# A change to a kernel

A Trainium2 kernel in Tile. Each change is traced through the code before it is run; then its result is given, and at the end why.

## The inputs

From the reference program:

~~~python
D_MODEL = 1024
BATCH = 1
SEQ = 128
DEPTH = 2
DEC_BATCH = 1
DEC_SEQ = 512
PAST_LEN = 256
GRID_W = 64
N_MIXERS = 3
N_ATTN = len(range(0, DEPTH, N_MIXERS))
N_REC = len(range(1, DEPTH, N_MIXERS))
N_FOUR = len(range(2, DEPTH, N_MIXERS))
ATTN_HEADS = 8
ATTN_DH = D_MODEL // ATTN_HEADS // 2
ATTN_DV = 2 * ATTN_DH
ROPE_THETA = 10000.0
Q_BLOCK = 128
REC_HEADS = 8
REC_DK = D_MODEL // REC_HEADS
REC_DV = D_MODEL // REC_HEADS
REC_CHUNK = 16
FOUR_GROUPS = 4
FOUR_DG = D_MODEL // FOUR_GROUPS
D_FF = ((8 * D_MODEL // 3 + 255) // 256) * 256
N_MOD = 6
EPS = 1e-6
kernel_name = 'hybrid_diffattn_hgrn2_fnet_prefix_dit_step'
F32 = jnp.float32
_drawn_inputs = setup_inputs
def setup_inputs(seed: int = 0) -> dict:
    key = jax.random.key(seed)
    ks = jax.random.split(key, 24)
    nrm = jax.random.normal
    d = D_MODEL
    return {
        'x_prompt': nrm(ks[0], (BATCH, SEQ, d), F32),
        'x_sample': nrm(ks[1], (DEC_BATCH, DEC_SEQ, d), F32),
        'cache_attn_k': nrm(ks[2], (DEC_BATCH, N_ATTN, PAST_LEN, ATTN_HEADS, 2, ATTN_DH), F32),
        'cache_attn_v': nrm(ks[3], (DEC_BATCH, N_ATTN, PAST_LEN, ATTN_HEADS, ATTN_DV), F32),
        'state_hgrn': 0.5 * nrm(ks[4], (DEC_BATCH, N_REC, 2, REC_HEADS, REC_DK, REC_DV), F32),
        'c': nrm(ks[5], (DEC_BATCH, d), F32),
        'c_ctx': nrm(ks[6], (d,), F32),
        'w_ada': nrm(ks[7], (DEPTH, d, N_MOD * d), F32) * d ** -0.5,
        'b_ada': 0.02 * nrm(ks[8], (DEPTH, N_MOD * d), F32),
        'g_norm_mix': 1.0 + 0.02 * nrm(ks[9], (DEPTH, d), F32),
        'g_norm_ffn': 1.0 + 0.02 * nrm(ks[10], (DEPTH, d), F32),
        'w_qkv_attn': nrm(ks[11], (N_ATTN, d, 3 * d), F32) * d ** -0.5,
        'lam_attn': 0.1 * nrm(ks[12], (N_ATTN, 4, ATTN_DH), F32),
        'g_subln_attn': 1.0 + 0.02 * nrm(ks[13], (N_ATTN, ATTN_DV), F32),
        'w_o_attn': nrm(ks[14], (N_ATTN, d, d), F32) * d ** -0.5,
        'w_in_rec': nrm(ks[15], (N_REC, d, 5 * d), F32) * d ** -0.5,
        'lb_logits_rec': 0.5 * nrm(ks[16], (2, DEPTH, REC_HEADS * REC_DK), F32),
        'g_out_rec': 1.0 + 0.02 * nrm(ks[17], (N_REC, REC_DV), F32),
        'w_o_rec': nrm(ks[18], (N_REC, d, d), F32) * d ** -0.5,
        'w_four': nrm(ks[19], (N_FOUR, d, d), F32) * d ** -0.5,
        'w_ffn_in': nrm(ks[20], (DEPTH, d, 2 * D_FF), F32) * d ** -0.5,
        'w_ffn_out': nrm(ks[21], (DEPTH, D_FF, d), F32) * D_FF ** -0.5,
        'g_final': 1.0 + 0.02 * nrm(ks[22], (d,), F32),
    }
def setup_inputs(seed=0):
    import zlib
    import numpy as np
    out = dict(_drawn_inputs(seed))
    spreads = {}
    factors = {'state_hgrn': 8.0,
     'g_norm_mix': 3.073,
     'g_norm_ffn': 3.06,
     'g_subln_attn': 4.652,
     'g_out_rec': 22.662,
     'g_final': 7.71,
     'cache_attn_k': 8.0,
     'cache_attn_v': 8.0}
    for name, (base, spread) in spreads.items():
        noise = np.random.default_rng([zlib.crc32(name.encode()), seed]).standard_normal(out[name].shape)
        drawn = base * np.exp(spread * noise) if base else spread * noise
        out[name] = jnp.asarray(drawn.astype(out[name].dtype))
    for name, factor in factors.items():
        out[name] = (out[name] * factor).astype(out[name].dtype)
    return out
~~~

## The kernel

This version passes the check below. Parts that the changes do not touch are left out, as marked.

~~~python
import math
from contextlib import ExitStack
from itertools import chain
import numpy as np
import concourse.bass as bass
import concourse.tile as tile
from concourse import mybir
from concourse.masks import make_identity
from concourse._compat import with_exitstack
F32 = mybir.dt.float32
F32R = mybir.dt.float32r
U8 = mybir.dt.uint8
AF = mybir.ActivationFunctionType
ALU = mybir.AluOpType
AX = mybir.AxisListType
PSUM = bass.MemoryType.PSUM
DRAM = bass.MemoryType.DRAM
P = 128
D = 1024
KT = D // P
NT = 5
TOK = NT * P
HTOK = TOK // 2
H = 8
DH = 64
NKV = 6
# ... lines 27 to 30 left out
LAM_INIT = 0.8 - 0.6 * math.exp(0.0)
FF_GROUPS = [(0, 8), (8, 15), (15, 22)]
@with_exitstack
def trunk_kernel(ctx: ExitStack, tc: tile.TileContext, I, O):
    nc = tc.nc
    cp = ctx.enter_context(tc.tile_pool(name="const", bufs=1))
    wp = ctx.enter_context(tc.tile_pool(name="weights", bufs=1))
    gp = ctx.enter_context(tc.tile_pool(name="acts", bufs=1))
    ps_now = {}
    def open_psum(sc, name, mm, tp):
        ps_now["pool"] = sc.enter_context(tc.tile_pool(name=name, bufs=1, space=PSUM, reuse_waits="tile"))
        ps_now["mm"], ps_now["tp"] = mm, tp
        return ps_now["pool"]
# ... lines 44 to 54 left out
    def matmul(*a, **k):
        in_order(nc.tensor.matmul(*a, **k))
    def transpose(*a, **k):
        in_order(nc.tensor.transpose(*a, **k))
    def mm_tile(shape, name):
        return ps_now["pool"].tile(shape, F32, name=name, tag="mm", bufs=ps_now["mm"])
    def tp_tile(shape, name):
        return ps_now["pool"].tile(shape, F32, name=name, tag="tp", bufs=ps_now["tp"])
    def xo_tile(name):
        return gp.tile([P, D], F32, name=name, tag="xo", bufs=5)
    ident = cp.tile([P, P], F32, name="ident")
    make_identity(nc, ident)
    mhalf = cp.tile([P, 8], F32, name="mhalf")
# ... lines 68 to 133 stand in the diff
            v = v.rearrange("p (a b) -> p a b", a=dims[0])
        elif len(dims) == 3:
            v = v.rearrange("p (a b c) -> p a b c", a=dims[0], b=dims[1])
        if len(dims) < 3:
            nc.sync.dma_start(out=v, in_=src)
        elif dims[0] <= dims[1]:
            for a in range(dims[0]):
                nc.sync.dma_start(out=v[:, a], in_=src[:, a])
        else:
            for b in range(dims[1]):
                nc.sync.dma_start(out=v[:, :, b], in_=src[:, :, b])
        return r[:, :n]
    def load_split(src, dims, lo_eng):
        r = load_raw(src, dims)
        n = r.shape[1]
        hi = wp.tile([P, 1024], F32R, name="wh", tag="wh", bufs=6)
        lo = wp.tile([P, 1024], F32R, name="wl", tag="wl", bufs=6)
# ... lines 151 to 164 stand in the diff
                matmul(
                    ps[32 * j : 32 * j + 32, :],
                    lhs,
                    r[:, 256 * j : 256 * j + 256],
                    start=(k == 0),
                    stop=(k == KT),
                )
            if k < KT:
# ... lines 173 to 178 stand in the diff
                    out=gdram[l, 0 if m == 2 else 1, :, 256 * j : 256 * j + 256], in_=R[32 * j : 32 * j + 2, :]
                )
        else:
            tp = tp_tile([P, 2 * P], "adatp")
            for i in range(2):
                transpose(tp[:, i * P : (i + 1) * P], R[:, i * P : (i + 1) * P], ident)
            w = {0: 0, 1: 1, 3: 2, 4: 3}[m]
            tv = tp.rearrange("p (i j c) -> p j i c", i=2, j=4)
            for g in range(2):
                dst = adaC[:, l, w, g, :].rearrange("p (j i) -> p j i", i=2)
# ... lines 189 to 195 stand in the diff
                        1.0,
                        vcol[:, o : o + KT].rearrange("p (j i) -> p j i", i=2),
# ... lines 198 to 217 stand in the diff
        return ss
    def sum_of(sq):
        if len(sq) > 1:
            nc.gpsimd.tensor_tensor(sq[1], sq[0], sq[1], ALU.add)
        return sq[-1]
    def region_tiles(pl):
        return (
# ... lines 225 to 293 stand in the diff
                QL = ap_.tile([P, 2, TOK], F32R, name="QL", tag="QL", bufs=2)
                V = ap_.tile([P, NKV + 1, 2, P], F32R, name="V", tag="V", bufs=2)
                heads[h] = (K, KP, QH, QL, V)
                def put_k(dst, src):
                    nc.scalar.activation(dst, src, AF.Copy)
                    nc.vector.tensor_tensor(dst[64:128], src[64:128], dst[64:128], ALU.subtract)
# ... lines 300 to 309 stand in the diff
                    n = 0
                    for k in range(KT):
                        wh, wl = (w[:, 384 * (k % 2) : 384 * (k % 2) + 384] for w in ch[k // 2])
                        for a, b in ((hT[0], wh), (hT[0], wl), (hT[1], wh)):
                            matmul(ps, a[:, k, ts_], b, start=(n == 0), stop=(n == 3 * KT - 1))
# ... lines 315 to 319 left out
                                ckd = ap_.tile([P, 2, 2, DH], F32, name="ckd", tag="ckd", bufs=2)
                                for dup in range(2):
                                    nc.sync.dma_start(out=ckd[:, :, dup, :], in_=ck[:, t, h])
                                cvr = ap_.tile([P, P], F32, name="cvr", tag="cvr", bufs=2)
# ... lines 324 to 336 left out
                        nkv_ = ap_.tile([P, 2 * P], F32, name="nkv", tag="nkv", bufs=1)
# ... lines 338 to 380 left out
            def scores(h, t):
                K, KP, QH, QL, V = heads[h]
# ... lines 383 to 387 left out
                rc = ap_.tile([P, 2], F32, name="rc", tag="rc", bufs=3)
                es = []
                for c in range(2):
                    S = psB.tile([P, 1024], F32, name="S", tag="S", bufs=2)
# ... lines 392 to 408 left out
            def turn(h, t, nkv, pd, rc, V):
                PH = ap_.tile([P, NKV, P], F32R, name="PH", tag="PH", bufs=1)
                PL = ap_.tile([P, NKV, P], F32R, name="PL", tag="PL", bufs=1)
                for c0 in range(0, nkv, 3):
                    m = min(3, nkv - c0)
                    tp = tp_tile([P, 3, P], "ptp")
                    for i in range(m):
                        transpose(tp[:, i, :], pd[:, (c0 + i) * P : (c0 + i + 1) * P], ident)
# ... lines 417 to 423 stand in the diff
                    vt = V[:, NKV if t == 0 else j].rearrange("p a d -> p (a d)")
                    for pp in (PH, PL):
                        matmul(ps, pp[:, j, :], vt, start=(n == 0), stop=(n == 2 * nkv - 1))
                        n += 1
                ol = ap_.tile([P, P], F32, name="ol", tag="ol", bufs=1)
                nc.scalar.activation(ol, ps[:, P:], AF.Copy)
                o = ap_.tile([P, P], F32, name="o", tag="o", bufs=2)
                nc.vector.tensor_tensor(o, ps[:, :P], ol, ALU.add)
# ... lines 432 to 480 stand in the diff
            psB = open_psum(sc, "psrec", 3, 1)
            wr = I["w_in_rec"][0].rearrange("(k p) (x h d) -> p k x h d", p=P, x=5, h=H)
            st = I["state_hgrn"][0, 0]
            heads = {}
            def view(X, off, *dims):
                return bass.AP(tensor=X.tensor, offset=X.offset + off, ap=[list(X.ap[0])] + [list(d) for d in dims])
            def project(h):
                CD = rp.tile([P, 2, TOK], F32, name="CD", tag="CD", bufs=2)
                Q2 = rp.tile([P, 2, TOK], F32, name="Q2", tag="Q2", bufs=2)
                F2 = rp.tile([P, 2, TOK], F32, name="F2", tag="F2", bufs=2)
                q = rp.tile([P, TOK], F32, name="q", tag="q", bufs=1)
                kd = rp.tile([P, TOK], F32, name="kd", tag="kd", bufs=1)
# ... lines 493 to 500 stand in the diff
                        hs = slice(half * HTOK, (half + 1) * HTOK)
                        n = 0
                        for k in range(KT):
                            if which == 2:
                                wh, wl = (w[:, P * k : P * k + P] for w in chb)
                            else:
                                c0 = 256 * (k % 4) + P * which
                                wh, wl = (w[:, c0 : c0 + P] for w in ch[k // 4])
# ... lines 509 to 517 left out
                        else:
# ... lines 519 to 522 left out
                            nc.vector.tensor_scalar(
                                view(CD, d * TOK + half * HTOK, [2, HTOK // 2], [1 + (1 - 2 * d) * TOK, 2]),
                                F2[:, d, hs].rearrange("p (a b) -> p a b", b=2),
                                -1.0,
                                1.0,
                                ALU.mult,
                                ALU.add,
                            )
# ... lines 531 to 537 stand in the diff
                    n = 0
                    for k in range(KT):
                        wh, wl = (w[:, 256 * (k % 4) : 256 * (k % 4) + 256] for w in cg[k // 4])
                        for a, b in ((hT[0], wh), (hT[0], wl), (hT[1], wh)):
                            matmul(ps, a[:, k, ts_], b, start=(n == 0), stop=(n == 3 * KT - 1))
                            n += 1
                        if k in (1, 3, 5):
                            yield
                    nc.scalar.activation(v[:, t], ps[:, :P], AF.Copy)
# ... lines 547 to 553 stand in the diff
                for t in range(NT):
                    ts_ = slice(t * P, (t + 1) * P)
                    matmul(pa[:, ts_], kd[:, ts_], q[:, ts_], start=True, stop=True)
                nc.scalar.activation(A.rearrange("p t s -> p (t s)"), pa[:, :TOK], AF.Copy)
                S = {}
# ... lines 559 to 648 left out
                pos = psB.tile([P, 1024], F32, name="po", tag="pa", bufs=2)
                for t in range(NT):
# ... lines 651 to 653 left out
                    if t:
                        matmul(o, Q2[:, 1, ts_], S[0, t], start=False, stop=False)
                        matmul(o, Q2[:, 0, ts_], S[1, t], start=False, stop=True)
                    po[t] = o
                    jk = rp.tile([P, P], F32, name="jk", tag="jk", bufs=1)
                    nc.scalar.activation(jk, o, AF.Square, accum_out=ss[:, t : t + 1])
# ... lines 660 to 686 stand in the diff
            def ha_tile():
# ... lines 688 to 736 stand in the diff
                hs = slice(half * HTOK, (half + 1) * HTOK)
                pss = []
                for u in range(2):
                    ps = mm_tile([P, HTOK], "psgu")
# ... lines 741 to 759 left out
            for gi, (f0, f1) in enumerate(FF_GROUPS):
                gT = region_tiles(reg_o)
                if gi == 0:
                    first = [ffn_chunks(f) for f in (0, 1)]
                    for half in range(2):
                        for f in range(2):
                            ffn_in(f, first[f], gT, f, half)
                for f in range(max(f0, 2), f1):
# ... lines 768 to 774 stand in the diff
                    if last and half == 1:
                        if l == 0:
                            nxt = region_tiles(reg_h)
                            def after(t):
                                nc.sync.dma_start(out=xdram[t], in_=xs[t])
                                norm_after(t, 1, 0, nxt)
                        else:
# ... lines 782 to 785 left out
                            def after(t):
                                yt = xr_tile()
                                sq = [
                                    row_sumsq(xs[t][:, 512 * i : 512 * i + 512], yt[:, 512 * i : 512 * i + 512])
                                    for i in range(2)
                                ]
                                rs = rstd_of(sum_of(sq), 1, 1.0 / D)
                                nc.vector.scalar_tensor_tensor(yt, xs[t], rs, gf, ALU.mult, ALU.mult)
# ... lines 794 to 821 stand in the diff
    inv = (10000.0 ** (-np.arange(16, dtype=np.float64) / 16)).astype(np.float32)
    ang = (pos[:, :, None] * inv).astype(np.float32).astype(np.float64)
    cos, sin = np.cos(ang), np.sin(ang)
    c = np.stack([cos, cos], 2).reshape(512, 64)
    s = np.stack([-sin, sin], 2).reshape(512, 64)
    sc = np.array([0.125, 1.0])
    cos_tab = (c[:, None, :] * sc[None, :, None]).astype(np.float32)
    sin_tab = np.repeat(s[:, None, :] * sc[None, :, None], 2, axis=1).astype(np.float32)
    cos_tab = cos_tab.reshape(4, P, 2, 64).transpose(1, 0, 2, 3)
    sin_tab = sin_tab.reshape(4, P, 4, 64).transpose(1, 0, 2, 3)
# ... lines 832 to 835 left out
        same = (i[:, None] // (2 * w)) == (i[None, :] // (2 * w))
# ... lines 837 to 854 left out
def kernel(**inputs):
# ... lines 856 to 858 left out
    arrays, I, O = {}, {}, {}
# ... lines 860 to 863 left out
        I[name] = nc.dram_tensor(name, a.shape, mybir.dt.from_np(a.dtype), kind="ExternalInput").ap()
    for name, shape in _OUTS.items():
        O[name] = nc.dram_tensor(name, shape, F32, kind="ExternalOutput").ap()
# ... lines 867 to 876 left out
~~~

## The check

Each version is built for the chip and then run in the instruction-level simulator with its race detector on. The run must end, and the outputs must be finite and agree with the reference within bounds. A version can fail by a data race, a semaphore race, a deadlock, NaN or inf, wrong values, a read of memory that it has not written, or a refusal by the build. The simulator fills memory that was never written with NaN and refuses most reads of bytes that still belong to an earlier tile. Tile gives a tile its slot at its first write; tiles of one tag take their slots in the order in which the code first writes them, while other ready work may be reordered; a deadlock over slots is found when the kernel is built. The race detector takes semaphore waits and drains, with what follows from them, as order. Queue order serves between TensorE's matmuls and transposes, except in the row-tile case below; on another engine it does not order a compute instruction's write after an earlier compute instruction's read, whatever the distance. It also counts as data races, when nothing orders them, two engines on one PSUM bank and 32-partition quadrant, reads included; two matmuls from different row tiles of one tiling mode into one bank and quadrant; and two Pool instructions in which different Q7 cores both read or both write the same 16 partitions, the cores being counted from each operand's start partition. A wait on an engine's compute instruction covers its earlier compute instructions. Most reads of SBUF or PSUM bytes last written under another tensor's name are refused, padding included.

## Change 1, to the kernel above

~~~diff
--- before.py
+++ after.py
@@ -68,66 +68,37 @@
     nc.gpsimd.memset(mhalf, -0.5)
     ones_r = cp.tile([1, 32], F32, name="ones_r")
     nc.vector.memset(ones_r, 1.0)
-    vrows = xo_tile("vrows")[:, :P]
-    nc.vector.memset(vrows, 0.0)
-    nc.sync.dma_start(out=vrows[0:8], in_=I["c_ctx"].rearrange("(k p) -> k p", p=P))
-    nc.sync.dma_start(out=vrows[8:16], in_=I["c"][0].rearrange("(k p) -> k p", p=P))
-    nc.sync.dma_start(out=vrows[16:32], in_=I["g_norm_mix"].rearrange("l (k p) -> (l k) p", p=P))
-    nc.sync.dma_start(out=vrows[32:48], in_=I["g_norm_ffn"].rearrange("l (k p) -> (l k) p", p=P))
-    nc.sync.dma_start(out=vrows[48:80], in_=I["lb_logits_rec"].rearrange("a l (k p) -> (a l k) p", p=P))
-    nc.sync.dma_start(out=vrows[80:81], in_=I["g_subln_attn"])
-    nc.sync.dma_start(out=vrows[81:82], in_=I["g_out_rec"])
-    lamx = xo_tile("lamx")
-    lamt = lamx[:, : 4 * DH].rearrange("p (a d) -> p a d", a=4)
-    nc.sync.dma_start(
-        out=lamt.rearrange("p a d -> p (a d)"),
-        in_=I["lam_attn"].rearrange("o a d -> o (a d)").to_broadcast([P, 4 * DH]),
-    )
+    sc0 = ExitStack()
+    psB0 = open_psum(sc0, "psattn", 2, 2)
+    crows = xo_tile("crows")[:, :P]
+    nc.vector.memset(crows, 0.0)
+    nc.sync.dma_start(out=crows[0:8], in_=I["c_ctx"].rearrange("(k p) -> k p", p=P))
+    nc.sync.dma_start(out=crows[8:16], in_=I["c"][0].rearrange("(k p) -> k p", p=P))
+    psc = tp_tile([P, P], "psc")
+    transpose(psc, crows, ident)
+    cT = cp.tile([P, KT, 32], F32, name="cT")
+    nc.vector.memset(cT, 0.0)
+    nc.scalar.activation(cT[:, :, 0:2], psc[:, 0:16].rearrange("p (g k) -> p k g", g=2), AF.Silu)
+    def spare_slots():
+        while True:
+            for tag, n in (("wr", 3), ("wh", 6), ("wl", 6)):
+                for _ in range(n):
+                    yield tag, n
     cosT = cp.tile([P, 4, 2, DH], F32, name="cosT")
     sinT = cp.tile([P, 4, 4, DH], F32, name="sinT")
     masks = cp.tile([P, 7, P], U8, name="masks")
-    sc0 = ExitStack()
-    psB0 = open_psum(sc0, "psattn", 2, 2)
-    psv = tp_tile([P, P], "psv")
-    transpose(psv, vrows, ident)
-    vcol = cp.tile([P, 82], F32, name="vcol")
-    nc.vector.tensor_copy(vcol, psv[:, :82])
-    cT = cp.tile([P, KT, 32], F32, name="cT")
-    nc.vector.memset(cT, 0.0)
-    nc.scalar.activation(cT[:, :, 0:2], vcol[:, 0:16].rearrange("p (g k) -> p k g", g=2), AF.Silu)
-    gsub = cp.tile([P, 1], F32, name="gsub")
-    nc.vector.tensor_scalar(gsub, vcol[:, 80:81], 1.0 - LAM_INIT, None, ALU.mult)
-    gout = vcol[:, 81:82]
-    lamp = lamx[:, 512 : 512 + 2 * DH].rearrange("p (a d) -> p a d", a=2)
-    lv = lamt.rearrange("p (a b) d -> p a b d", b=2)
-    nc.vector.tensor_tensor(lamp, lv[:, :, 0, :], lv[:, :, 1, :], ALU.mult)
-    lams = cp.tile([P, 2], F32, name="lams")
-    nc.vector.tensor_reduce(lams, lamp, AX.X, ALU.add)
-    nc.scalar.activation(lams, lams, AF.Exp)
-    nlam = cp.tile([P, 1], F32, name="nlam")
-    nc.vector.tensor_tensor(nlam, lams[:, 1:2], lams[:, 0:1], ALU.subtract)
-    nc.vector.tensor_scalar(nlam, nlam, LAM_INIT, None, ALU.subtract)
-    lbv = vcol[:, 48:80].rearrange("p (a l k) -> p a l k", a=2, l=2)
-    lbm = cp.tile([P, 2, KT], F32, name="lbm")
-    nc.vector.tensor_tensor(lbm, lbv[:, :, 0, :], lbv[:, :, 1, :], ALU.max)
-    lbe = cp.tile([P, 2, 2, KT], F32, name="lbe")
-    for l in range(2):
-        nc.vector.tensor_tensor(lbe[:, l], lbv[:, :, l, :], lbm, ALU.subtract)
-    nc.scalar.activation(lbe, lbe, AF.Exp)
-    nc.vector.tensor_tensor(lbm, lbe[:, 0], lbe[:, 1], ALU.add)
-    nc.vector.reciprocal(lbm, lbm)
-    for l in range(2):
-        nc.vector.tensor_tensor(lbe[:, l], lbe[:, l], lbm, ALU.mult)
-    lb = cp.tile([P, 2, KT], F32, name="lb")
-    nc.vector.tensor_tensor(lb, lbe[:, 0], lbe[:, 1], ALU.add)
-    nc.vector.tensor_tensor(lb, lb, lbe[:, 0], ALU.subtract)
-    omlb = cp.tile([P, 2, KT], F32, name="omlb")
-    nc.vector.tensor_scalar(omlb, lb, -1.0, 1.0, ALU.mult, ALU.add)
     adaC = cp.tile([P, 2, 4, 2, KT], F32, name="adaC")
     gdram = dp.tile([2, 2, 2, D], F32, name="gdram")
     xdram = dp.tile([NT, P, D], F32, name="xdram")
-    def load_raw(src, dims):
-        r = wp.tile([P, 1024], F32, name="wr", tag="wr", bufs=3)
+    def drain(gen):
+        for _ in gen:
+            pass
+    def take(gen, n=1):
+        for _ in range(n):
+            next(gen, None)
+    def load_raw(src, dims, slots=None):
+        tag, n = next(slots) if slots else ("wr", 3)
+        r = wp.tile([P, 1024], F32, name="wr", tag=tag, bufs=n)
         n = int(np.prod(dims))
         v = r[:, :n]
         if len(dims) == 2:
@@ -151,14 +122,16 @@
         nc.scalar.activation(hi[:, :n], r, AF.Copy)
         lo_eng.tensor_tensor(lo[:, :n], r, hi[:, :n], ALU.subtract)
         return hi[:, :n], lo[:, :n]
-    def ada(l, m):
-        ps = mm_tile([P, 256], "psada")
+    def ada(l, m, ps=None, slots=None):
+        if ps is None:
+            ps = mm_tile([P, 256], "psada")
         for k in range(KT + 1):
             if k < KT:
-                r = load_raw(I["w_ada"][l, k * P : (k + 1) * P, m * D : (m + 1) * D], [D])
+                r = load_raw(I["w_ada"][l, k * P : (k + 1) * P, m * D : (m + 1) * D], [D], slots)
                 lhs = cT[:, k, :]
             else:
-                r = wp.tile([1, D], F32, name="brow", tag="wr", bufs=3)
+                tag, n = next(slots) if slots else ("wr", 3)
+                r = wp.tile([1, D], F32, name="brow", tag=tag, bufs=n)
                 nc.sync.dma_start(out=r, in_=I["b_ada"][l : l + 1, m * D : (m + 1) * D])
                 lhs = ones_r
             for j in range(4):
@@ -173,6 +146,9 @@
                 yield
         R = cp.tile([P, 256], F32, name="adaR", tag="adaR", bufs=1)
         nc.scalar.activation(R, ps, AF.Copy)
+        ada_put(l, m, R)
+        yield
+    def ada_put(l, m, R):
         if m in (2, 5):
             for j in range(4):
                 nc.sync.dma_start(
@@ -189,7 +165,7 @@
                 if m in (0, 3):
                     nc.vector.tensor_copy(dst, tv[:, :, :, g])
                 else:
-                    o = (16 if m == 1 else 32) + KT * l
+                    o = (0 if m == 1 else 16) + KT * l
                     nc.vector.scalar_tensor_tensor(
                         dst,
                         tv[:, :, :, g],
@@ -198,20 +174,106 @@
                         ALU.add,
                         ALU.mult,
                     )
-        yield
-    def load_gates(pl, l, gi):
+    def load_gates(gate_tile, l, gi):
         out = []
         for g in range(2):
-            t = pl.tile([P, D], F32, name="gate", tag="gate", bufs=2)
+            t = gate_tile()
             nc.sync.dma_start(out=t, in_=gdram[l, gi, g : g + 1, :].to_broadcast([P, D]))
             out.append(t)
         return out
+    def ada_parts(l, m):
+        R = cp.tile([P, 256], F32, name="adaR", tag="adaR", bufs=1)
+        steps = [(cT[:, k, :], I["w_ada"][l, k * P : (k + 1) * P, m * D : (m + 1) * D], P) for k in range(KT)]
+        steps.append((ones_r, I["b_ada"][l : l + 1, m * D : (m + 1) * D], 1))
+        for i in range(0, len(steps), 3):
+            raw = []
+            for lhs, src, n in steps[i : i + 3]:
+                r = wp.tile([n, D], F32, name="ar", tag="wr", bufs=3)
+                nc.sync.dma_start(out=r, in_=src)
+                raw.append((lhs, r))
+            yield
+            ps = mm_tile([P, 256], "psada")
+            for k, (lhs, r) in enumerate(raw):
+                for j in range(4):
+                    matmul(
+                        ps[32 * j : 32 * j + 32, :],
+                        lhs,
+                        r[:, 256 * j : 256 * j + 256],
+                        start=(k == 0),
+                        stop=(k == len(raw) - 1),
+                    )
+            if i == 0:
+                nc.scalar.activation(R, ps, AF.Copy)
+            else:
+                nc.vector.tensor_tensor(R, R, ps, ALU.add)
+            if i + 3 >= len(steps):
+                ada_put(l, m, R)
+            yield
+    def ada_units(sets, ps=None, slots=None):
+        for l, m in sets:
+            yield from ada(l, m, ps, slots)
+    ada0 = psB0.tile([P, 1024], F32, name="ada0", tag="S", bufs=2)
+    slots = spare_slots()
+    first = ada_units([(0, 0)], ada0[:, 0:256], slots)
+    take(first, 4)
+    vrows = xo_tile("vrows")[:, :P]
+    nc.vector.memset(vrows, 0.0)
+    nc.sync.dma_start(out=vrows[0:16], in_=I["g_norm_mix"].rearrange("l (k p) -> (l k) p", p=P))
+    nc.sync.dma_start(out=vrows[16:32], in_=I["g_norm_ffn"].rearrange("l (k p) -> (l k) p", p=P))
+    nc.sync.dma_start(out=vrows[32:64], in_=I["lb_logits_rec"].rearrange("a l (k p) -> (a l k) p", p=P))
+    nc.sync.dma_start(out=vrows[64:65], in_=I["g_subln_attn"])
+    nc.sync.dma_start(out=vrows[65:66], in_=I["g_out_rec"])
+    lamx = xo_tile("lamx")
+    lamt = lamx[:, : 4 * DH].rearrange("p (a d) -> p a d", a=4)
+    nc.sync.dma_start(
+        out=lamt.rearrange("p a d -> p (a d)"),
+        in_=I["lam_attn"].rearrange("o a d -> o (a d)").to_broadcast([P, 4 * DH]),
+    )
+    psv = tp_tile([P, P], "psv")
+    transpose(psv, vrows, ident)
+    vcol = cp.tile([P, 66], F32, name="vcol")
+    nc.vector.tensor_copy(vcol, psv[:, :66])
+    drain(first)
+    gsub = cp.tile([P, 1], F32, name="gsub")
+    nc.vector.tensor_scalar(gsub, vcol[:, 64:65], 1.0 - LAM_INIT, None, ALU.mult)
+    gout = vcol[:, 65:66]
+    lamp = lamx[:, 512 : 512 + 2 * DH].rearrange("p (a d) -> p a d", a=2)
+    lv = lamt.rearrange("p (a b) d -> p a b d", b=2)
+    nc.vector.tensor_tensor(lamp, lv[:, :, 0, :], lv[:, :, 1, :], ALU.mult)
+    lams = cp.tile([P, 2], F32, name="lams")
+    nc.vector.tensor_reduce(lams, lamp, AX.X, ALU.add)
+    nc.scalar.activation(lams, lams, AF.Exp)
+    nlam = cp.tile([P, 1], F32, name="nlam")
+    nc.vector.tensor_tensor(nlam, lams[:, 1:2], lams[:, 0:1], ALU.subtract)
+    nc.vector.tensor_scalar(nlam, nlam, LAM_INIT, None, ALU.subtract)
+    lbv = vcol[:, 32:64].rearrange("p (a l k) -> p a l k", a=2, l=2)
+    lbm = cp.tile([P, 2, KT], F32, name="lbm")
+    nc.vector.tensor_tensor(lbm, lbv[:, :, 0, :], lbv[:, :, 1, :], ALU.max)
+    lbe = cp.tile([P, 2, 2, KT], F32, name="lbe")
+    for l in range(2):
+        nc.vector.tensor_tensor(lbe[:, l], lbv[:, :, l, :], lbm, ALU.subtract)
+    nc.scalar.activation(lbe, lbe, AF.Exp)
+    nc.vector.tensor_tensor(lbm, lbe[:, 0], lbe[:, 1], ALU.add)
+    nc.vector.reciprocal(lbm, lbm)
+    for l in range(2):
+        nc.vector.tensor_tensor(lbe[:, l], lbe[:, l], lbm, ALU.mult)
+    lb = cp.tile([P, 2, KT], F32, name="lb")
+    nc.vector.tensor_tensor(lb, lbe[:, 0], lbe[:, 1], ALU.add)
+    nc.vector.tensor_tensor(lb, lb, lbe[:, 0], ALU.subtract)
+    omlb = cp.tile([P, 2, KT], F32, name="omlb")
+    nc.vector.tensor_scalar(omlb, lb, -1.0, 1.0, ALU.mult, ALU.add)
     def rstd_of(ss, n, scale):
         ms = cp.tile([P, 8], F32, name="ms", tag="ms", bufs=3)
         nc.gpsimd.tensor_scalar(ms[:, :n], ss, scale, EPS, ALU.mult, ALU.add)
         rs = cp.tile([P, 8], F32, name="rs", tag="rs", bufs=3)
         nc.gpsimd.tensor_tensor(rs[:, :n], ms[:, :n], mhalf[:, :n], ALU.pow)
         return rs[:, :n]
+    def x_in(t):
+        return I["x_prompt"][0] if t == 0 else I["x_sample"][0, (t - 1) * P : t * P, :]
+    def load_x(xload, t):
+        xt = xo_tile("x")
+        nc.sync.dma_start(out=xt, in_=xload(t))
+        return xt
     def row_sumsq(xt, scratch):
         ss = cp.tile([P, 1], F32, name="nss", tag="nss", bufs=4)
         nc.scalar.activation(scratch, xt, AF.Square, accum_out=ss)
@@ -225,69 +287,102 @@
             pl.tile([P, KT, TOK], F32R, name="Thi", tag="Thi", bufs=1),
             pl.tile([P, KT, TOK], F32R, name="Tlo", tag="Tlo", bufs=1),
         )
+    def turn_x(xr, hf, tp=None):
+        if tp is None:
+            tp = tp_tile([P, 4, P], "ntp")
+        for i in range(4):
+            k = 4 * hf + i
+            transpose(tp[:, i, :], xr[:, k * P : (k + 1) * P], ident)
+        return tp
     def norm_to_hT(sq, xt, xr, ha_tile, t, l, which, hT):
-        g = 0 if t == 0 else 1
         rs = rstd_of(sum_of(sq), 1, 1.0 / D)
         nc.vector.tensor_scalar(xr, xt, rs, None, ALU.mult)
+        turned_to_hT(xr, ha_tile, t, l, which, hT)
+    def turned_to_hT(xr, ha_tile, t, l, which, hT, tps=None, eng=None):
+        g = 0 if t == 0 else 1
         ts_ = slice(t * P, (t + 1) * P)
         for hf in range(2):
-            tp = tp_tile([P, 4, P], "ntp")
-            for i in range(4):
-                k = 4 * hf + i
-                transpose(tp[:, i, :], xr[:, k * P : (k + 1) * P], ident)
+            tp = tps[hf] if tps else turn_x(xr, hf)
             ks = slice(4 * hf, 4 * hf + 4)
             ha = ha_tile()
             a = adaC[:, l, 2 * which + 1, g, ks].unsqueeze(2).to_broadcast([P, 4, P])
             b = adaC[:, l, 2 * which, g, ks].unsqueeze(2).to_broadcast([P, 4, P])
             nc.vector.tensor_tensor(ha, tp, a, ALU.mult)
-            nc.gpsimd.tensor_tensor(ha, ha, b, ALU.add)
+            (eng or nc.gpsimd).tensor_tensor(ha, ha, b, ALU.add)
             nc.scalar.activation(hT[0][:, ks, ts_], ha, AF.Copy)
             nc.vector.tensor_tensor(hT[1][:, ks, ts_], ha, hT[0][:, ks, ts_], ALU.subtract)
-    def drain(gen):
-        for _ in gen:
-            pass
-    def take(gen, n=1):
-        for _ in range(n):
-            next(gen, None)
-    def ada_units(sets):
-        for l, m in sets:
-            yield from ada(l, m)
-    def put_oT(oT, o_tiles, h0, h1, t, gcol):
+    def put_oT(oT, src, h0, h1, t, gcol):
         ts_ = slice(t * P, (t + 1) * P)
         tp = tp_tile([P, 4, P], "otp")
         n = h1 - h0
         for i in range(n):
-            transpose(tp[:, i, :], o_tiles[t][:, (h0 + i) * P : (h0 + i + 1) * P], ident)
+            transpose(tp[:, i, :], src[:, i * P : (i + 1) * P], ident)
         nc.scalar.activation(oT[0][:, h0:h1, ts_], tp[:, :n], AF.Copy, scale=gcol)
         nc.vector.scalar_tensor_tensor(
             oT[1][:, h0:h1, ts_], tp[:, :n], gcol, oT[0][:, h0:h1, ts_], ALU.mult, ALU.subtract
         )
     def oT_units(oT, o_tiles, gcol):
         for t in range(NT):
-            put_oT(oT, o_tiles, 0, 4, t, gcol)
+            put_oT(oT, o_tiles[t][:, : 4 * P], 0, 4, t, gcol)
             yield
-            put_oT(oT, o_tiles, 4, H - 1, t, gcol)
+            put_oT(oT, o_tiles[t][:, 4 * P : 7 * P], 4, H - 1, t, gcol)
             yield
-    def attention(regA, hT, o_tiles, psB):
+    def w_chunks(w, k0, nk, half, lo_eng):
+        wv = w.rearrange("(k p) n -> p k n", p=P)
+        out = []
+        for k in range(0, nk, 2):
+            m = min(2, nk - k)
+            out.append(load_split(wv[:, k0 + k : k0 + k + m, 512 * half : 512 * half + 512], [m, 512], lo_eng))
+        return out
+    def row_products(ps, actT, chunks, ks, t):
+        ts_ = slice(t * P, (t + 1) * P)
+        for k in ks:
+            wh, wl = (w[:, 512 * (k % 2) : 512 * (k % 2) + 512] for w in chunks[k // 2])
+            for i, (a, b) in enumerate(((actT[0], wh), (actT[0], wl), (actT[1], wh))):
+                matmul(ps, a[:, k, ts_], b, start=(k == ks[0] and i == 0), stop=(k == ks[-1] and i == 2))
+            yield k
+    def part_units(oT, chunks, half, xs, xload, gates, xc_tile):
+        cs = slice(512 * half, 512 * half + 512)
+        for t in range(NT):
+            xc = xc_tile()
+            nc.sync.dma_start(out=xc, in_=xload(t)[:, cs])
+            ps = mm_tile([P, 512], "psr")
+            for k in row_products(ps, oT, chunks, range(H - 1), t):
+                if k % 2:
+                    yield
+            nc.vector.tensor_tensor(xs[t][:, cs], ps, gates[0 if t == 0 else 1][:, cs], ALU.mult)
+            nc.gpsimd.tensor_tensor(xs[t][:, cs], xs[t][:, cs], xc, ALU.add)
+            yield
+    def attention(regA, hT, o_tiles, psB, xs0):
         with ExitStack() as sc:
             ap_ = sc.enter_context(tc.tile_pool(name="attn", bufs=1, reuse_waits="tile"))
             def rows_tile(shape=(P, 2, 2, 2, DH)):
                 return ap_.tile(list(shape), F32, name="rows", tag="rows", bufs=2)
-            for t in range(NT):
-                xt, xr = xo_tile("x0"), xo_tile("xr0")
-                nc.sync.dma_start(
-                    out=xt, in_=I["x_prompt"][0] if t == 0 else I["x_sample"][0, (t - 1) * P : t * P, :]
-                )
-                norm_to_hT([row_sumsq(xt, xr)], xt, xr, lambda: rows_tile((P, 4, P)), t, 0, 0, hT)
             wq = I["w_qkv_attn"][0].rearrange("(k p) (x h d) -> p k x h d", p=P, x=3, h=H)
             ck = I["cache_attn_k"][0, 0].rearrange("(t p) h c d -> p t h c d", p=P)
             cv = I["cache_attn_v"][0, 0].rearrange("(t p) h d -> p t h d", p=P)
             heads = {}
             late = []
-            def run_late():
-                while late:
-                    late.pop(0)()
-            def project(h):
+            def early_tile():
+                return ap_.tile([P, 4, P], F32, name="early", tag="e", bufs=3)
+            def unit_rows(t):
+                if t >= len(xs0):
+                    xs0.append(load_x(x_in, t))
+                xt = xs0[t]
+                sq = [
+                    row_sumsq(xt[:, 512 * i : 512 * i + 512], early_tile().rearrange("p a b -> p (a b)"))
+                    for i in range(2)
+                ]
+                rs = rstd_of(sum_of(sq), 1, 1.0 / D)
+                nc.vector.tensor_scalar(xt, xt, rs, None, ALU.mult)
+            def to_hT(t, tps=None, eng=None):
+                turned_to_hT(xs0[t], early_tile, t, 0, 0, hT, tps, eng)
+            def load_qkv(h):
+                return [
+                    load_split(wq[:, 2 * c : 2 * c + 2, :, h, :], [2, 3, P], nc.gpsimd if h else nc.vector)
+                    for c in range(4)
+                ]
+            def project(h, ch=None):
                 K = ap_.tile([P, 2, NKV, P], F32R, name="K", tag="K", bufs=2)
                 KP = ap_.tile([P, 2, P], F32R, name="KP", tag="KP", bufs=2)
                 QH = ap_.tile([P, 2, TOK], F32R, name="QH", tag="QH", bufs=2)
@@ -300,10 +395,7 @@
                 def put_v(i, src, eng):
                     nc.scalar.activation(V[:, i, 0, :], src, AF.Copy)
                     eng.tensor_tensor(V[:, i, 1, :], src, V[:, i, 0, :], ALU.subtract)
-                ch = [
-                    load_split(wq[:, 2 * c : 2 * c + 2, :, h, :], [2, 3, P], nc.gpsimd if h else nc.vector)
-                    for c in range(4)
-                ]
+                ch = ch or load_qkv(h)
                 for t in range(NT):
                     ts_ = slice(t * P, (t + 1) * P)
                     ps = mm_tile([P, 3 * P], "psqkv")
@@ -417,7 +509,8 @@
                     nc.scalar.activation(PH[:, c0 : c0 + m], tp[:, :m], AF.Copy)
                     nc.vector.tensor_tensor(PL[:, c0 : c0 + m], tp[:, :m], PH[:, c0 : c0 + m], ALU.subtract)
                 return PH, PL
-            def values(h, t, nkv, pd, rc, V, PH, PL):
+            def values(h, t, nkv, pd, rc, V, PH, PL, dst=None):
+                dst = o_tiles[t][:, h * P : (h + 1) * P] if dst is None else dst
                 ps = mm_tile([P, 2 * P], "pso")
                 n = 0
                 for j in range(nkv):
@@ -432,49 +525,90 @@
                 ss = ap_.tile([P, 1], F32, name="oss", tag="oss", bufs=2)
                 nc.scalar.activation(ol, o, AF.Square, scale=rc[:, 0:1], accum_out=ss)
                 rs = rstd_of(ss, 1, 1.0 / P)
-                nc.vector.tensor_scalar(
-                    o_tiles[t][:, h * P : (h + 1) * P], o, rc[:, 0:1], rs, ALU.mult, ALU.mult
-                )
-            o_tiles.extend(xo_tile("orow") for _ in range(NT))
-            for _ in project(0):
+                nc.vector.tensor_scalar(dst, o, rc[:, 0:1], rs, ALU.mult, ALU.mult)
+            mods = ada_units([(0, 1)], ada0[:, 512:768], slots)
+            unit_rows(0)
+            wide = psB.tile([P, 1024], F32, name="wide", tag="S", bufs=2).rearrange("p (h i s) -> p h i s", h=2, i=4)
+            tps = [turn_x(xs0[0], hf, wide[:, hf]) for hf in range(2)]
+            drain(mods)
+            ch = load_qkv(0)
+            unit_rows(1)
+            tps1 = [turn_x(xs0[1], hf, mm_tile([P, 4, P], "ntp")) for hf in range(2)]
+            to_hT(0, tps, nc.vector)
+            to_hT(1, tps1)
+            nc.sync.dma_start(out=cosT, in_=I["cos_tab"])
+            nc.sync.dma_start(out=sinT, in_=I["sin_tab"])
+            mods = ada_units([(0, 2)], ada0[:, 256:512])
+            for i, _ in enumerate(project(0, ch)):
+                if i % 4 == 0 and i // 4 + 2 < NT:
+                    unit_rows(i // 4 + 2)
+                if i % 4 == 1 and i // 4 + 2 < NT:
+                    to_hT(i // 4 + 2)
+                if i >= 4:
+                    take(mods)
                 if len(late) > 1:
                     late.pop(0)()
+            drain(mods)
+            o_tiles.extend(xo_tile("orow") for _ in range(NT))
             pend = None
-            oT = None
-            for h in range(H):
-                if h < H - 1:
-                    fill, n = project(h + 1), 1
-                else:
-                    oT = region_tiles(regA)
-                    fill = chain(
-                        ada_units([(0, 2)]), oT_units(oT, o_tiles, gsub), ada_units([(0, 3), (0, 4), (0, 5)])
-                    )
-                    n = 3
+            pe["strict"] = True
+            mods = chain(ada_parts(0, 3), ada_parts(0, 4))
+            for h in range(H - 1):
+                fill = project(h + 1)
                 for t in range(NT):
-                    pe["strict"] = h < H - 1
-                    if t == 0 and h == 0:
-                        run_late()
                     cur = scores(h, t)
                     rows_ready = late[:]
                     late.clear()
-                    take(fill, 2 * n)
+                    take(fill, 2)
                     if pend is not None:
                         pt = turn(*pend)
-                    take(fill, 2 * n)
+                    if t in (1, 3) and h:
+                        take(mods)
+                    take(fill, 2)
                     for fn in rows_ready:
                         fn()
                     if pend is not None:
                         values(*pend, *pt)
                     pend = cur
-                if h < H - 1:
-                    drain(fill)
+                drain(fill)
+            for fn in late:
+                fn()
+            drain(mods)
+            h = H - 1
+            oT = region_tiles(regA)
+            tags = iter(("K", "QH"))
+            gates = load_gates(lambda: ap_.tile([P, D], F32, name="gate", tag=next(tags), bufs=2), 0, 0)
+            w = I["w_o_attn"][0]
+            chunks = [w_chunks(w, 0, KT, half, nc.gpsimd) for half in range(2)]
+            o7 = ap_.tile([P, NT, P], F32, name="o7", tag="QL", bufs=2)
+            fill = chain(
+                oT_units(oT, o_tiles, gsub),
+                *(
+                    part_units(oT, chunks[half], half, o_tiles, x_in, gates, lambda: rows_tile((P, 512)))
+                    for half in range(2)
+                ),
+            )
+            for t in range(NT):
+                cur = scores(h, t)
+                take(fill, 4)
+                pt = turn(*pend)
+                if t >= 2:
+                    put_oT(oT, o7[:, t - 2], h, H, t - 2, gsub)
+                take(fill, 3)
+                if t == 0:
+                    values(*pend, *pt)
+                else:
+                    values(*pend, *pt, dst=o7[:, t - 1])
+                pend = cur
+            take(fill, 4)
             pt = turn(*pend)
+            put_oT(oT, o7[:, NT - 2], h, H, NT - 2, gsub)
+            take(fill, 3)
+            values(*pend, *pt, dst=o7[:, NT - 1])
             pe["strict"] = False
-            values(*pend, *pt)
             drain(fill)
-            for t in range(NT):
-                put_oT(oT, o_tiles, H - 1, H, t, gsub)
-            return oT
+            put_oT(oT, o7[:, NT - 1], h, H, NT - 1, gsub)
+            return oT, [c[3] for c in chunks]
     def hgrn(regB, hT, o_tiles):
         with ExitStack() as sc:
             rp = sc.enter_context(tc.tile_pool(name="rec", bufs=1, reuse_waits="tile"))
@@ -493,8 +627,9 @@
                 v = rp.tile([P, NT, P], F32, name="v", tag="v", bufs=2)
                 gt = rp.tile([P, NT, P], F32, name="gt", tag="gt", bufs=3)
                 heads[h] = (CD, Q2, F2, q, kd, v, gt)
-                ch = [load_split(wr[:, 4 * c : 4 * c + 4, 0:4:3, h, :], [4, 2, P], nc.gpsimd) for c in range(2)]
-                chb = load_split(wr[:, :, 4, h, :], [8, P], nc.gpsimd)
+                lo_eng = nc.gpsimd if h else nc.vector
+                ch = [load_split(wr[:, 4 * c : 4 * c + 4, 0:4:3, h, :], [4, 2, P], lo_eng) for c in range(2)]
+                chb = load_split(wr[:, :, 4, h, :], [8, P], lo_eng)
                 for which in range(3):
                     for half in range(2):
                         ps = mm_tile([P, HTOK], "psf")
@@ -531,7 +666,7 @@
                             nc.vector.tensor_tensor(Q2[:, 1 - d, hs], q[:, hs], F2[:, d, hs], ALU.mult)
                         yield
                 nc.gpsimd.tensor_tensor(kd, CD[:, 0], CD[:, 1], ALU.add)
-                cg = [load_split(wr[:, 4 * c : 4 * c + 4, 1:3, h, :], [4, 2, P], nc.gpsimd) for c in range(2)]
+                cg = [load_split(wr[:, 4 * c : 4 * c + 4, 1:3, h, :], [4, 2, P], lo_eng) for c in range(2)]
                 for t in range(NT):
                     ts_ = slice(t * P, (t + 1) * P)
                     ps = mm_tile([P, 2 * P], "psvg")
@@ -547,7 +682,7 @@
                     nc.scalar.activation(gt[:, t], ps[:, P:], AF.Sigmoid)
                     nc.vector.tensor_tensor(gt[:, t], ps[:, P:], gt[:, t], ALU.mult)
                     yield
-            def core(h):
+            def core(h, o7=None):
                 CD, Q2, F2, q, kd, v, gt = heads.pop(h)
                 A = rp.tile([P, NT, P], F32, name="A", tag="A", bufs=1)
                 pa = psB.tile([P, 1024], F32, name="pa", tag="pa", bufs=2)
@@ -660,27 +795,45 @@
                     yield 1
                 rs = rstd_of(ss, NT, 1.0 / P)
                 for t in range(NT):
-                    nc.vector.scalar_tensor_tensor(
-                        o_tiles[t][:, hs], po[t], rs[:, t : t + 1], gt[:, t], ALU.mult, ALU.mult
-                    )
+                    dst = o_tiles[t][:, hs] if h < H - 1 else o7[:, t]
+                    nc.vector.scalar_tensor_tensor(dst, po[t], rs[:, t : t + 1], gt[:, t], ALU.mult, ALU.mult)
             o_tiles.extend(xo_tile("orow") for _ in range(NT))
             drain(project(0))
-            oT = None
-            for h in range(H):
-                if h < H - 1:
-                    fill = project(h + 1)
-                else:
-                    oT = region_tiles(regB)
-                    fill = chain(oT_units(oT, o_tiles, gout), ada_units([(1, 2), (1, 3), (1, 4), (1, 5)]))
-                pe["strict"] = h < H - 1
+            pe["strict"] = True
+            for h in range(H - 1):
+                fill = project(h + 1)
                 for n in core(h):
                     take(fill, n)
                 drain(fill)
+            oT = region_tiles(regB)
+            tags = iter(("CD", "Q2"))
+            gates = load_gates(lambda: rp.tile([P, D], F32, name="gate", tag=next(tags), bufs=2), 1, 0)
+            w = I["w_o_rec"][0]
+            chunks = [w_chunks(w, 0, KT, half, nc.gpsimd) for half in range(2)]
+            fill = chain(
+                oT_units(oT, o_tiles, gout),
+                *(
+                    part_units(
+                        oT,
+                        chunks[half],
+                        half,
+                        o_tiles,
+                        lambda t: xdram[t],
+                        gates,
+                        lambda: rp.tile([P, 512], F32, name="xc", tag="xc", bufs=2),
+                    )
+                    for half in range(2)
+                ),
+            )
+            o7 = rp.tile([P, NT, P], F32, name="o7", tag="gt", bufs=3)
+            for n in core(H - 1, o7):
+                take(fill, n)
             pe["strict"] = False
+            drain(fill)
             for t in range(NT):
-                put_oT(oT, o_tiles, H - 1, H, t, gout)
-            return oT
-    def out_and_ffn(l, oT, reg_o, reg_h, w_o, xload):
+                put_oT(oT, o7[:, t], H - 1, H, t, gout)
+            return oT, [c[3] for c in chunks]
+    def out_and_ffn(l, oT, w7, xs, reg_o, reg_h):
         with ExitStack() as sc:
             fp = sc.enter_context(tc.tile_pool(name=f"ffn{l}", bufs=1, reuse_waits="tile"))
             open_psum(sc, f"psffn{l}", 6, 2)
@@ -688,49 +841,36 @@
                 return fp.tile([P, 4, P], F32, name="ha", tag="ha", bufs=2)
             def xr_tile():
                 return fp.tile([P, D], F32, name="xr", tag="xr", bufs=2)
-            def rows_out(actT, chunks, nk, xs, gates, half, after):
+            def gate_tile():
+                return fp.tile([P, D], F32, name="gate", tag="gate", bufs=2)
+            def add_rows(ps, t, half, gates):
                 cs = slice(512 * half, 512 * half + 512)
+                tmp = fp.tile([P, 512], F32, name="rtmp", tag="rtmp", bufs=2)
+                nc.vector.tensor_tensor(tmp, ps, gates[0 if t == 0 else 1][:, cs], ALU.mult)
+                nc.vector.tensor_tensor(xs[t][:, cs], xs[t][:, cs], tmp, ALU.add)
+            def rows_out(actT, chunks, nk, gates, half, after):
                 for t in range(NT):
-                    ts_ = slice(t * P, (t + 1) * P)
                     ps = mm_tile([P, 512], "psr")
-                    n = 0
-                    for k in range(nk):
-                        wh, wl = (w[:, 512 * (k % 2) : 512 * (k % 2) + 512] for w in chunks[k // 2])
-                        for a, b in ((actT[0], wh), (actT[0], wl), (actT[1], wh)):
-                            matmul(ps, a[:, k, ts_], b, start=(n == 0), stop=(n == 3 * nk - 1))
-                            n += 1
-                    tmp = fp.tile([P, 512], F32, name="rtmp", tag="rtmp", bufs=2)
-                    nc.vector.tensor_tensor(tmp, ps, gates[0 if t == 0 else 1][:, cs], ALU.mult)
-                    nc.vector.tensor_tensor(xs[t][:, cs], xs[t][:, cs], tmp, ALU.add)
+                    drain(row_products(ps, actT, chunks, range(nk), t))
+                    add_rows(ps, t, half, gates)
                     if after is not None:
                         after(t)
-            def w_chunks(w, k0, nk, half):
-                wv = w.rearrange("(k p) n -> p k n", p=P)
-                out = []
-                for k in range(0, nk, 2):
-                    m = min(2, nk - k)
-                    out.append(
-                        load_split(wv[:, k0 + k : k0 + k + m, 512 * half : 512 * half + 512], [m, 512], nc.vector)
-                    )
-                return out
-            gates = load_gates(fp, l, 0)
-            xs = []
-            for t in range(NT):
-                xt = xo_tile("x")
-                nc.sync.dma_start(out=xt, in_=xload(t))
-                xs.append(xt)
             hT = region_tiles(reg_h)
             def norm_after(t, l_, which, dst):
                 xr = xr_tile()
                 sq = [row_sumsq(xs[t][:, 512 * i : 512 * i + 512], xr[:, 512 * i : 512 * i + 512]) for i in range(2)]
                 norm_to_hT(sq, xs[t], xr, ha_tile, t, l_, which, dst)
-            rows_out(oT, w_chunks(w_o, 0, KT, 0), KT, xs, gates, 0, None)
-            rows_out(
-                oT, w_chunks(w_o, 0, KT, 1), KT, xs, gates, 1,
-                lambda t: norm_after(t, l, 1, hT),
-            )
-            fill = ada_units([(1, 0), (1, 1)] if l == 0 else [])
-            gates = load_gates(fp, l, 1)
+            gates = load_gates(gate_tile, l, 0)
+            for t in range(NT):
+                for half in range(2):
+                    ps = mm_tile([P, 512], "psr")
+                    drain(row_products(ps, oT, [w7[half]] * 4, range(H - 1, H), t))
+                    add_rows(ps, t, half, gates)
+                norm_after(t, l, 1, hT)
+            fill = ada_units([(0, 5), (1, 0), (1, 1), (1, 2), (1, 3), (1, 4), (1, 5)] if l == 0 else [])
+            if l == 0:
+                mtmp = load_raw(I["lvl_masks"], [7, P])
+                nc.gpsimd.tensor_copy(masks.rearrange("p l s -> p (l s)"), mtmp)
             wi = I["w_ffn_in"][l].rearrange("(k p) (u n) -> p k u n", p=P, u=2)
             nxt = None
             def ffn_in(f, ch, gT, i, half):
@@ -768,7 +908,9 @@
                     ch = ffn_chunks(f)
                     for half in range(2):
                         ffn_in(f, ch, gT, f - f0, half)
-                        take(fill)
+                        take(fill, 2)
+                    if f == 6:
+                        gates = load_gates(gate_tile, l, 1)
                 last = gi == len(FF_GROUPS) - 1
                 for half in range(2):
                     after = None
@@ -794,28 +936,22 @@
                                 nc.sync.dma_start(
                                     out=O["y_p"] if t == 0 else O["y_s"][(t - 1) * P : t * P, :], in_=yt
                                 )
-                    rows_out(gT, w_chunks(I["w_ffn_out"][l], f0, f1 - f0, half), f1 - f0, xs, gates, half, after)
+                    chunks = w_chunks(I["w_ffn_out"][l], f0, f1 - f0, half, nc.vector)
+                    rows_out(gT, chunks, f1 - f0, gates, half, after)
             return nxt
-    nc.sync.dma_start(out=cosT, in_=I["cos_tab"])
-    nc.sync.dma_start(out=sinT, in_=I["sin_tab"])
-    mtmp = xo_tile("mtmp")
-    nc.sync.dma_start(out=mtmp[:, : 7 * P], in_=I["lvl_masks"].rearrange("p l s -> p (l s)"))
-    nc.vector.tensor_copy(masks.rearrange("p l s -> p (l s)"), mtmp[:, : 7 * P])
-    drain(ada_units([(0, 0), (0, 1)]))
-    x_in = lambda t: I["x_prompt"][0] if t == 0 else I["x_sample"][0, (t - 1) * P : t * P, :]
     with ExitStack() as s_b:
         with ExitStack() as s_a:
             regA = s_a.enter_context(tc.tile_pool(name="regA", bufs=1, side="left"))
             o_tiles = []
-            oT = attention(regA, region_tiles(regA), o_tiles, psB0)
+            oT, w7 = attention(regA, region_tiles(regA), o_tiles, psB0, [])
             sc0.close()
             regB = s_b.enter_context(tc.tile_pool(name="regB", bufs=1, side="right", reuse_waits="tile"))
-            hT = out_and_ffn(0, oT, regA, regB, I["w_o_attn"][0], x_in)
+            hT = out_and_ffn(0, oT, w7, o_tiles, regA, regB)
         o_tiles = []
-        oT = hgrn(regB, hT, o_tiles)
+        oT, w7 = hgrn(regB, hT, o_tiles)
         with ExitStack() as s_a:
             regA = s_a.enter_context(tc.tile_pool(name="regA2", bufs=1, side="left", reuse_waits="tile"))
-            out_and_ffn(1, oT, regB, regA, I["w_o_rec"][0], lambda t: xdram[t])
+            out_and_ffn(1, oT, w7, o_tiles, regB, regA)
 def _tables():
     n = np.arange(512)
     pos = np.stack([n // GRID_W, n % GRID_W], 1).astype(np.float32)
~~~

### Trace

1. The diff, hunk by hunk.
 - Setup: `crows` (tag `xo`) feeds `cT`; PSUM opens earlier; `spare_slots` cycles tags `wr`, `wh`, `wl`; `load_raw` takes a slot source.
 - `ada`: optional `ps` and `slots`; `ada_put` split out; `vcol` offsets 16/32 become 0/16.
 - New `ada_parts`, `ada0` (tag `S`), `vrows` now 66 rows and `vcol` 66 columns, `load_x`, `turn_x`, `turned_to_hT`, `row_products`, `part_units`; `w_chunks` moved out of `out_and_ffn`.
 - `attention`: rows normalised in place, tag `e`, `o7` in tag `QL`, gates in `K`/`QH`, output projection of heads 0-6 inside head 7.
 - `hgrn`: the same, with `o7` in `gt`, gates in `CD`/`Q2`, new `xc`.
 - `out_and_ffn`: only k = 7 remains; more `ada` sets; masks; second gates at `f == 6`.
 - Driver: `o_tiles` becomes `xs`.

2. `vcol` indices. `vrows` rows are 0-15 mix, 16-31 ffn, 32-63 logits, 64, 65. `o = (0 if m == 1 else 16) + KT * l` gives 0, 8, 16, 24; `lbv` reads 32:64, `gsub` 64, `gout` 65. `cT` reads `psc[:, 0:16]`, from rows 0-15 of `crows`, memset over all 128 partitions first. All agree.

3. Does `ada` through `ada0` damage a neighbour group? (0,0) uses columns 0:256 and (0,2) 256:512 of bank 0, (0,1) 512:768 in bank 1. By the Trainium skill's PSUM page a first matmul clears the bits of its whole bank and quadrant. (0,0) is drained and copied to `R` before (0,2) starts, so no two groups are open in one bank and quadrant. Tile serialises engines on a bank within a tensor. Closed.

4. PSUM size: `S` 2x2 banks, `mm` 2, `tp` 2: 8. `ada0` and `wide` fill both `S` slots; their last readers are (0,2)'s copy to `R` and `to_hT(0, tps, ...)`, both before `scores(0, 0)`. `tps1` takes both `mm` slots and is read by `to_hT(1, tps1)` before `psqkv` is written. No cycle.

5. Spare slots: (0,0) takes 9 tiles: wr x3, wh x6; (0,1) takes wl x6, wr x3. Each is written by DMA and read by matmul, with nothing held, before `load_qkv(0)`. Each is 4096 bytes, as its tag. Closed.

6. Does `project(0)` read `hT` too early? Three yields on k plus one at the tile's end look like four a tile, which matches the four takes per score tile. `to_hT(2)` is at i = 1, `to_hT(3)` at 5, `to_hT(4)` at 9; tile 2 starts after i = 7, tile 4 after 15. Writes come first. `xo` order: crows, vrows, lamx, x0, x1, then x2-x4 over the first three, whose readers are earlier; `orow` follows after every x is turned.

7. `late`: `run_late()` is gone. At h = 0 the last entries run after `scores(0, 0)`, as heads above 0 always did, and tile 0 is the prompt tile with its own `KP`. After head 6 `for fn in late: fn()` runs before head 7. The closures' bodies are left out; as in the other heads, they run before `scores(h, 1)`.

8. `ada_parts`: 9 steps, three groups of 3, two yields each, 6 a set, 12 in total. Takes: t = 1, 3 for h = 1..6, also 12. Loads come at t = 1 and matmuls at t = 3, so three `wr` slots are held between; `project` loads its chunks at its first take (t = 0), and none is printed in between. `R` is copied then added in place; each part has its own start and stop. `psada` takes the second `mm` slot beside an open `psqkv` and is evacuated at once. Complete.

9. Head 7: is `o_tiles` overwritten before it is read? `oT_units` has 10 units, 7 taken at t = 0; the pending head-6 tile 4 is written by `values` at the end of t = 0, and unit 10 reads it at t = 1. `part_units` starts after unit 10, so no transposed row is replaced early. It reads oT k = 0..6 only. Columns 896:1024 are first written by its product, then `xc` is added. `o7[:, t-1]` is written at iteration t, turned at t + 1; tiles 3 and 4 are turned after the loop.

10. Shared tags: the gate needs 4096 bytes; K has 6144, QH 5120, CD and Q2 5120. `o7` 2560 fits QL 5120 and equals `gt`. The previous owner in each case is head 6 or earlier, already past its last read. `rows_tile((P, 512))` is 2048, the tag's size.

11. `chunks` for two halves makes 8 `wh` tiles against 6 slots. Does the seventh write block for ever? It waits for `chunks[0][0]`, whose last reader is half 0's matmul, which waits for half-0 chunks only. The held `c[3]` pair leaves enough. Other ACT and Pool work may go ahead of the blocked write, and under `strict` half 0 precedes half 1 on PE. Raw tiles seven and eight occupy two of three `wr` slots, with no other user there. Closed, resting on that freedom of reordering.

12. Strict order now covers head 7 in `hgrn`, with `tp` of one slot. `put_oT` transposes and evacuates within one unit, so its slot needs no later PE work. Whether `core` keeps a `tp` tile open across a yield stands in left-out lines.

13. `out_and_ffn`: `[w7[half]] * 4` with k = 7 gives index 3, second 512 columns: right. 9 yields per set; by f = 6, 20 takes, so (0,5) is finished before `load_gates(gate_tile, l, 1)`. 7 sets need 63 of 80 takes, so layer 1's values exist. `masks` is written by Pool from SBUF before `hgrn`; `xdram` is written in layer 0 before `hgrn` loads it.

14. Space: `e` and `xc` could add 6 and 4 KiB; both totals need left-out tiles, and `e` may already be a scores tag.

15. Weighing: no printed line breaks an order, a shape or a slot. The riskiest access is the seventh chunk write, closed by half 0's reads depending on half 0 alone. Residual risk is a slot cycle in `hgrn`'s left-out lines, then space. The forecast is a pass.

Verdict before the run: it passes the check (chance of passing: 71 in 100).

### Result

The version passed the check.

## Why change 1 passed

A near version deadlocked:

~~~text
DeadlockException: Deadlock detected!
Tile wr_3594 (needed by I-3595, InstDMACopy from kernel.py::112) is waiting for a slot of tag 'wr' (without tag= or offset=, a tile's tag is its name) of pool 'weights' (bufs=3); all of that tag's slots are held by ar_3406, ar_3408, ar_3410.
Tile cvr_4213 (needed by I-4214, InstDMACopy from kernel.py::416) is waiting for a slot of tag 'cvr' (without tag= or offset=, a tile's tag is its name) of pool 'attn' (bufs=2); all of that tag's slots are held by cvr_3638, cvr_3754.
[cut]
~~~

From that version to this one:

~~~diff
--- before.py
+++ after.py
@@ -207,7 +207,7 @@
             else:
                 nc.vector.tensor_tensor(R, R, ps, ALU.add)
+            if i + 3 >= len(steps):
+                ada_put(l, m, R)
             yield
-        ada_put(l, m, R)
-        yield
     def ada_units(sets, ps=None, slots=None):
         for l, m in sets:
@@ -683,6 +683,5 @@
                     nc.vector.tensor_tensor(gt[:, t], ps[:, P:], gt[:, t], ALU.mult)
                     yield
-            o7 = rp.tile([P, NT, P], F32, name="o7", tag="gt", bufs=3)
-            def core(h):
+            def core(h, o7=None):
                 CD, Q2, F2, q, kd, v, gt = heads.pop(h)
                 A = rp.tile([P, NT, P], F32, name="A", tag="A", bufs=1)
@@ -827,5 +826,6 @@
                 ),
             )
-            for n in core(H - 1):
+            o7 = rp.tile([P, NT, P], F32, name="o7", tag="gt", bufs=3)
+            for n in core(H - 1, o7):
                 take(fill, n)
             pe["strict"] = False
~~~

The place most easily broken is the three `wr` slots. `ada_parts` loads three `ar` tiles, yields, and only the next `take(mods)` issues the matmuls that free them. `project(h + 1)` loads its chunks through the same tag at t = 0 of each head, so no `ar` group may stay open across a head boundary.

Here each set has 6 yields, and `if t in (1, 3) and h:` gives two takes a head. Loads therefore fall on t = 1 and matmuls on t = 3, through all 12 takes.

The near version put `ada_put` behind a yield of its own: 7 a set. Take 7 (h = 4, t = 1) did only `ada_put`. Take 8 (h = 4, t = 3) loaded the second set's first group, whose matmuls came at take 9 (h = 5, t = 1). In between, `project(6)` needs `wr`. The message shows it: `wr_3594` waits on `ar_3406, ar_3408, ar_3410`. Under `pe["strict"] = True` those matmuls likely queue behind `project(6)`'s, which need the chunk (the body of `in_order` is left out). The `cvr` wait likely follows from this.

The rule comes from the message and the code: a slot is freed only after its tile's last use, for the `ar` tiles here the matmuls that read them. Moving `o7` likely plays no part, since a slot is given at first write.

On a chip. No chip run of this version is shown, and a pass in the simulator leaves that open.

The trace in hindsight. The forecast was right. Step 8 decided it: it counted 6 yields a set, 12 takes, load at t = 1, matmul at t = 3, and chunk loads at t = 0. The recount agrees.

Step 15 ranked the seventh chunk write as riskiest; the near run points instead to the slots step 8 had closed.

Step 6 (yields of `project`), step 7 (`late`), step 12 (`tp` in `core`) and step 14 (space) rested on left-out lines; step 11 rested on freedom to reorder. The pass settles, for the build and the simulator, the doubts of steps 11, 12 and 14.

To carry over. When a generator that holds all slots of a shared tag across a yield is interleaved by counted takes, count the yields of each set and check that every load and its release fall between two loads by the tag's other user, the second set included.
